# A change to a kernel

A Trainium2 kernel in raw Bass. Each change is traced through the code before it is run; then its result is given, and at the end why.

## The inputs

From the reference program:

~~~python
D_MODEL = 1024
BATCH = 1
SEQ = 512
DEPTH = 2
N_MIXERS = 2
HEAD_DIM = 64
N_HEADS = D_MODEL // HEAD_DIM
N_KV_HEADS = N_HEADS // 4
GROUP = N_HEADS // N_KV_HEADS
Q_DIM = N_HEADS * HEAD_DIM
KV_DIM = N_KV_HEADS * HEAD_DIM
QKV_DIM = Q_DIM + 2 * KV_DIM
WINDOW = 128
BLOCK = 128
ROT_DIM = HEAD_DIM // 4
ROPE_THETA = 500000.0
CONV_CH = D_MODEL
CONV_WIDTH = 31
D_FF = 2816
FFN_RES_WEIGHT = 0.5
NORM_EPS = 1e-6
LN_EPS = 1e-5
N_ATTN_LAYERS = (DEPTH + 1) // 2
N_CONV_LAYERS = DEPTH // 2
kernel_name = "hybrid_swa_sink_conformer_conv_macaron"
_drawn_inputs = setup_inputs
def setup_inputs(seed: int = 0) -> dict:
    key = jax.random.key(seed)
    ks = jax.random.split(key, 20)
    def nrm(k, shape, scale):
        return jax.random.normal(k, shape, jnp.float32) * scale
    na, nc = N_ATTN_LAYERS, N_CONV_LAYERS
    return {
        "x": nrm(ks[0], (BATCH, SEQ, D_MODEL), 1.0),
        "norm_pre": 1.0 + nrm(ks[1], (DEPTH, 3, D_MODEL), 0.05),
        "norm_post": 1.0 + nrm(ks[2], (DEPTH, 3, D_MODEL), 0.05),
        "w_ffn_in": nrm(ks[3], (DEPTH, 2, D_MODEL, 2 * D_FF), D_MODEL ** -0.5),
        "w_ffn_out": nrm(ks[4], (DEPTH, 2, D_FF, D_MODEL), D_FF ** -0.5),
        "attn_w_qkv": nrm(ks[5], (na, D_MODEL, QKV_DIM), D_MODEL ** -0.5),
        "attn_b_qkv": nrm(ks[6], (na, QKV_DIM), 0.02),
        "attn_w_o": nrm(ks[7], (na, Q_DIM, D_MODEL), Q_DIM ** -0.5),
        "attn_b_o": nrm(ks[8], (na, D_MODEL), 0.02),
        "attn_sinks": nrm(ks[9], (na, N_HEADS), 0.5),
        "conv_w_pw1": nrm(ks[10], (nc, D_MODEL, 2 * CONV_CH), D_MODEL ** -0.5),
        "conv_b_pw1": nrm(ks[11], (nc, 2 * CONV_CH), 0.02),
        "conv_w_dw": nrm(ks[12], (nc, CONV_WIDTH, CONV_CH), CONV_WIDTH ** -0.5),
        "conv_b_dw": nrm(ks[13], (nc, CONV_CH), 0.02),
        "conv_ln_g": 1.0 + nrm(ks[14], (nc, CONV_CH), 0.05),
        "conv_ln_b": nrm(ks[15], (nc, CONV_CH), 0.02),
        "conv_w_pw2": nrm(ks[16], (nc, CONV_CH, D_MODEL), CONV_CH ** -0.5),
        "conv_b_pw2": nrm(ks[17], (nc, D_MODEL), 0.02),
    }
def setup_inputs(seed=0):
    import zlib
    import numpy as np
    out = dict(_drawn_inputs(seed))
    spreads = {}
    factors = {'attn_sinks': 3.917, 'conv_b_pw1': 4.851, 'conv_ln_b': 5.182, 'conv_b_pw2': 3.273}
    for name, (base, spread) in spreads.items():
        noise = np.random.default_rng([zlib.crc32(name.encode()), seed]).standard_normal(out[name].shape)
        drawn = base * np.exp(spread * noise) if base else spread * noise
        out[name] = __import__('jax').numpy.asarray(drawn.astype(out[name].dtype))
    for name, factor in factors.items():
        out[name] = (out[name] * factor).astype(out[name].dtype)
    return out
~~~

## The kernel

This version passes the check below. Parts that the changes do not touch are left out, as marked.

~~~python
from contextlib import ExitStack
import numpy as np
import concourse.bass as bass
from concourse import mybir
F32 = mybir.dt.float32
F32R = mybir.dt.float32r
BF16 = mybir.dt.bfloat16
ALU = mybir.AluOpType
ACT = mybir.ActivationFunctionType
AX = mybir.AxisListType
P = 128
D = 1024
T = 512
KD = D // P
FF = 2816
KF = FF // P
FFN_GROUPS = (8, 8, 6)
HEADS, KV, HD = 16, 4, 64
GROUP = HEADS // KV
ROT, THETA = HD // 4, 500000.0
NB = T // P
CW = 31
RING = 4
BLK = 8
SLOT = BLK * P
EPS, LN_EPS = 1e-6, 1e-5
PH = 4
NT = T // PH
GC = P // PH
GROUPS = P // GC
SHIFTS = (CW - 2 + PH) // PH + 1
PAD = SHIFTS - 1
TAPS = SHIFTS * PH
EARLY = 4
SUBS = 6
HALF_WEIGHT = (0, 2, 3, 5)
SWAP = [*range(ROT // 2, ROT), *range(ROT // 2), *range(ROT, 32)]
FFN_SLOTS = 2 * KF + KD * len(FFN_GROUPS)
QKV_SLOTS, DOWN_SLOTS, PW1_SLOTS = 12, KD, 2 * KD
FFN0 = 0
QKV = FFN0 + FFN_SLOTS
WO = QKV + QKV_SLOTS
FFN1 = WO + DOWN_SLOTS
FFN2 = FFN1 + FFN_SLOTS
PW1 = FFN2 + FFN_SLOTS
PW2 = PW1 + PW1_SLOTS
FFN3 = PW2 + DOWN_SLOTS
SLOTS = FFN3 + FFN_SLOTS
COLS, _at = {}, 0
for _name, _n in (("pre", SUBS * KD), ("post", SUBS * KD), ("b_qk", 10), ("b_o", KD), ("b_pw1", 2 * KD),
                  ("ln_g", KD), ("ln_b", KD), ("b_pw2", KD),
                  ("sinks", HEADS), ("b_v", KV * HD)):
    COLS[_name] = _at
    _at += _n
N_COLS = _at
def head_of(cp, b, cc):
    c = 2 * cp + cc
    return (2 * (c // GROUP) + b) * GROUP + c % GROUP
def build_program(nc, stream, xT, cols_in, rope_c, rope_s, ident_in, ident_b_in, mask_in, taps_in, conv_in,
                  u_dram, z_dram, outT):
    ctx = ExitStack()
    with ctx:
        def sb(name, shape, dt=F32):
            return ctx.enter_context(nc.sbuf_tensor(name, shape, dt))
        def sem(name):
            return ctx.enter_context(nc.semaphore(name))
        h = sb("h_resid", [P, KD, T])
        x_hi, x_lo = sb("x_hi", [P, KD, T], F32R), sb("x_lo", [P, KD, T], F32R)
        a_hi, a_lo = sb("a_hi", [P, BLK, T], F32R), sb("a_lo", [P, BLK, T], F32R)
# ... lines 70 to 72 left out
        G, U = sb("gate_tmp", [P, 2, T]), sb("up_tmp", [P, 2, T])
# ... lines 74 to 77 left out
        rc, rs = sb("rope_cos", [P, T]), sb("rope_sin", [P, T])
        ident = sb("ident", [P, P])
        ident_b, mask = sb("ident_b", [P, P], BF16), sb("mask", [P, 2, 2 * P], BF16)
        ones = sb("ones", [P, P])
        eps, tiny = sb("eps", [P, 2]), sb("tiny", [P, 2])
        qT = sb("qT", [P, KD, T])
        kT = sb("kT", [P, 2, T])
        V = sb("V", [P, NB, KV * HD])
        r_col, root_col = sb("r_col", [P, NB]), sb("root_col", [P, NB])
        mx, m_row, neg_m = sb("mx", [P, 2, 4]), sb("m_row", [P, 4]), sb("neg_m", [P, 2, 4])
        sink_in, sink_e = sb("sink_in", [P, 2, 4]), sb("sink_e", [P, 2, 4])
        row_sum, den = sb("row_sum", [P, 2, 4]), sb("den", [P, 4])
        fv = f[:, :, :].rearrange("p a n -> p (a n)")
        prob = [fv[:, i * 1024:(i + 1) * 1024].rearrange("p (j k) -> p j k", j=4) for i in range(2)]
        probT = [fv[:, 2048 + i * 1024:2048 + (i + 1) * 1024].rearrange("p (kb c) -> p kb c", kb=2)
                 for i in range(2)]
        Vf = V[:, :, :].rearrange("p a n -> p (a n)")
        u = [Vf[:, i * T:(i + 1) * T] for i in range(2)]
        ug = sb("u_groups", [P, 2, GROUPS, PAD + NT])
        taps = sb("taps", [P, 2, GROUPS, SHIFTS, PH])
        conv_c = sb("conv_consts", [P, GC + P + KD * GROUPS])
        same_c, same_q, b_dw = conv_c[:, 0:GC], conv_c[:, GC:GC + P], conv_c[:, GC + P:]
        extra = sb("tap_matrix", [P, SHIFTS * P])
        flat = (fv[:, i * SHIFTS * P:(i + 1) * SHIFTS * P] for i in range(KD * T // (SHIFTS * P)))
        mats = [m.rearrange("p (m c q) -> p m c q", m=SHIFTS, c=GC) for m in (*flat, extra[:, :])]
        kf = kT[:, :, :].rearrange("p a n -> p (a n)")
        zg = [z.rearrange("p (g n) -> p g n", g=GROUPS) for z in (kf[:, 0:T], kf[:, T:2 * T], rc[:, :], rs[:, :])]
        zsq = [z.rearrange("p (g n) -> p g n", g=GROUPS) for z in (G[:, 0, :], U[:, 0, :], ss[:, :])]
        m0, dl, var = sb("mean_early", [P, NT]), sb("mean_rest", [P, NT]), sb("var", [P, NT])
        dl_sq, std = m0, var
        early = sq[:, 0, :].rearrange("p (j n) -> p j n", j=EARLY)
        dl_diag, std_diag = G[:, 1, :], U[:, 1, :]
        y = qT
        diag = sq[:, 0, :].rearrange("p (t c) -> p t c", t=NB)
        bank = [ctx.enter_context(nc.psum_tensor(f"bank{i}", [P, T], F32)) for i in range(8)]
        STAT, BCAST = bank[4], bank[5]
        OUT_BANKS = 0, 1, 2, 3
        PE_OUT = len(OUT_BANKS)
        gains = [G[:, :, :].rearrange("p a n -> p (a n)")[:, k * P:(k + 1) * P] for k in range(PE_OUT)]
        def keys(n):
            return 2 * P if n else P
        def scored(out, n):
            return out[:, 0:2 * keys(n)].rearrange("p (c k) -> p c k", c=2)
        def v_out(t):
            return bank[2 + t // 2][:, t % 2 * 2 * P:(t % 2 + 1) * 2 * P]
        s_raw = [sem(f"raw_loaded{i}") for i in range(RING)]
        s_h0 = [sem(f"x_loaded{k}") for k in range(KD)]
        s_const, s_cols = sem("consts_loaded"), sem("cols_loaded")
        s_ones, s_zeros = sem("ones_written"), sem("zeros_written")
        s_hi, s_lo = sem("weight_hi"), sem("weight_lo")
        s_raw0 = [sem(f"first_raw_loaded{i}") for i in range(RING)]
        s_hi0, s_lo0 = sem("first_weight_hi"), sem("first_weight_lo")
        s_mm = sem("slot_multiplied")
        s_mm0, s_evac0 = sem("first_half_multiplied"), sem("first_half_evacuated")
        s_evac = sem("slot_evacuated")
        s_half = sem("post_gain_halved")
        s_xhi, s_x = sem("x_hi_ready"), sem("x_ready")
        s_hsq, s_hacc = sem("h_squared"), sem("h_sq_added")
        s_fsq, s_facc = sem("f_squared"), sem("f_sq_added")
        s_h = sem("h_updated")
        s_stat, s_root, s_diag = sem("sum_sq_done"), sem("root_done"), sem("rms_inverted")
        s_bc, s_rpre = sem("rms_broadcast"), sem("r_pre_ready")
        s_act, s_prod, s_ahi, s_a = sem("gate_activated"), sem("gate_times_up"), sem("a_hi_ready"), sem("a_ready")
        s_dve = sem("vector_chain")
        s_qb, s_rope = sem("qk_biased"), sem("qk_rotated")
        s_v = sem("v_ready")
        s_qk, s_m, s_exp, s_p = sem("scores_ready"), sem("max_ready"), sem("exp_done"), sem("probs_ready")
        s_t, s_ta, s_tb = sem("probs_transposed"), sem("probT_prev"), sem("probT_own")
        s_pv, s_ohi, s_o = sem("pv_done"), sem("o_hi_ready"), sem("o_ready")
        s_sig, s_u = sem("gate_sigmoid"), sem("u_ready")
        s_taps = [sem(f"taps_loaded{i}") for i in range(2)]
        s_ud = [sem(f"u_in_dram{i}") for i in range(2)]
        s_ug = [sem(f"u_groups_loaded{i}") for i in range(2)]
        s_zd = [sem(f"z_in_dram{i}") for i in range(4)]
        s_y = [sem(f"y_loaded{j}") for j in range(KD)]
        s_mat, s_cv, s_zg = sem("tap_matrix_ready"), sem("group_convolved"), sem("z_groups_ready")
        s_early = sem("early_groups_added")
        s_m0mm, s_m0, s_zc = sem("early_mean_summed"), sem("early_mean_ready"), sem("z_centred")
        s_zsq, s_sqmm, s_dlmm = sem("z_squared"), sem("z_sq_summed"), sem("rest_summed")
        s_dl, s_dldiag, s_var = sem("rest_mean_ready"), sem("rest_mean_spread"), sem("var_ready")
        s_lroot, s_ldiag, s_lbc = sem("std_ready"), sem("std_inverted"), sem("mean_and_std_broadcast")
# ... lines 159 to 163 left out
        HALVES = slice(0, T // 2), slice(T // 2, T)
        def col(name, i):
            return cols[:, COLS[name] + i:COLS[name] + i + 1]
        def blk(ring, s, k, width=P):
            return ring[:, s, k * width:(k + 1) * width]
        block = ctx.enter_context(nc.Block())
        @block.sync
        def _(sp):
            def first_slots(half, done):
                at = slice(half * SLOT // 2, (half + 1) * SLOT // 2)
                for s in range(RING):
                    sp.dma_start(raw[:, s, at], stream[s, :, at]).then_inc(done[s], 16)
            def x_chunks(k0, k1):
                for k in range(k0, k1):
                    sp.dma_start(h[:, k, :], xT[k * P:(k + 1) * P, :]).then_inc(s_h0[k], 16)
# ... lines 179 to 184 left out
            def load(n, s):
                sp.wait_ge(s_lo, n + (1 - RING))
                sp.dma_start(raw[:, s, :], stream[bass.ds(n, 1), :, :].rearrange("a p n -> p (a n)")
                             ).then_inc(s_raw[s], 16)
            def loads(turn0, turn1):
                with sp.Fori(turn0, turn1) as i:
                    for s in range(RING):
                        load(RING * i + s, s)
            def by_groups(dram, j):
                return dram[j, :, :].rearrange("(g c) (q n) -> (c q) g n", g=GROUPS, q=PH)
            def load_taps(j):
                if j >= 2:
                    sp.wait_ge(s_mat, GROUPS * (j - 1))
                sp.dma_start(taps[:, j % 2, :, :, :].rearrange("p g m q -> p (g m q)"), taps_in[j, :, :]
                             ).then_inc(s_taps[j % 2], 16)
            def store_u(j):
                sp.wait_ge(s_u, j + 1)
                sp.dma_start(u_dram[j, :, :], u[j % 2]).then_inc(s_ud[j % 2], 16)
            def load_groups(j):
                sp.wait_ge(s_ud[j % 2], 16 * (j // 2 + 1))
                if j >= 2:
                    sp.wait_ge(s_cv, GROUPS * (j - 1))
                sp.dma_start(ug[:, j % 2, :, PAD:], by_groups(u_dram, j)).then_inc(s_ug[j % 2], 16)
            def store_z(j):
                sp.wait_ge(s_zc, j + 1)
                sp.dma_start(by_groups(z_dram, j), zg[j % 4]).then_inc(s_zd[j % 4], 16)
            def load_y(j):
                sp.wait_ge(s_zd[j % 4], 16 * (j // 4 + 1))
                sp.dma_start(y[:, j, :], z_dram[j, :, :]).then_inc(s_y[j], 16)
# ... lines 214 to 243 left out
            for m in range(KD):
                if m < PE_OUT:
                    sp.wait_ge(s_final, m + 1)
                else:
                    sp.wait_ge(s_h, (SUBS - 1) * KD + m - PE_OUT + 1)
                sp.dma_start(outT[m * P:(m + 1) * P, :], h[:, m, :]).then_inc(s_out, 16)
            sp.wait_ge(s_out, 16 * KD)
        @block.gpsimd
        def _(pool):
            pool.wait_ge(s_h0[KD - 1], 16)
            for dst, src in ((ident_b, ident_b_in), (ident, ident_in), (rc, rope_c), (rs, rope_s)):
                pool.dma_start(dst[:, :], src[:, :]).then_inc(s_const, 16)
            pool.dma_start(mask[:, :, :], mask_in[:, :, :]).then_inc(s_const, 16)
            pool.dma_start(conv_c[:, :], conv_in[:, :]).then_inc(s_const, 16)
            for i in range(2):
                nc.gpsimd.memset(ug[:, i, :, 0:PAD], 0.0).then_inc(s_zeros, 1)
        CONSTS = 6 * 16
        @block.tensor
        def _(pe):
            def mm3(out, lw, lx, first, last):
                nc.tensor.matmul(out, lw[0], lx[0], start=first, stop=False)
                nc.tensor.matmul(out, lw[0], lx[1], start=False, stop=False)
                return nc.tensor.matmul(out, lw[1], lx[0], start=False, stop=last)
            def x_block(s, k, last=KD - 1):
                return mm3(bank[s][:, :], (blk(w_hi, s, k), blk(w_lo, s, k)), (x_hi[:, k, :], x_lo[:, k, :]),
                           k == 0, k == last)
            def keep_warm(count, out=7):
                for _ in range(count):
                    nc.tensor.matmul(bank[out][:, :], ident_b[:, :], mask[:, :, :], start=True, stop=True)
            def add_columns(src, first, last, blocks=range(NB)):
                for t in blocks:
                    ins = nc.tensor.matmul(STAT[:, t:t + 1], src[:, t * P:(t + 1) * P], ones[:, 0:1],
                                           start=(first and t == 0), stop=last, skip_group_check=True)
                return ins
            def broadcast():
                return nc.tensor.matmul(BCAST[:, :], ones[:, :], sq[:, 0, :],
                                        start=True, stop=True)
            def four_slots(n0, blocks, hi_ready, lo_ready, before_last, among_last):
                x = {KD: (x_hi, x_lo), -KD: (a_hi, a_lo)}[blocks]
                for k in range(KD - 1):
                    pe.wait_ge(*hi_ready(k))
# ... lines 285 to 304 left out
            def first_body(n0, sub):
                def columns():
                    if sub:
                        pe.wait_ge(s_root, 2 * sub)
                    pe.wait_ge(s_hacc, (KD - 2) * sub + KD - 2)
                    add_columns(f[:, 0, :], True, False)
                    pe.wait_ge(s_hsq, KD * sub + KD)
                    add_columns(f[:, KD - 1, :], False, True).then_inc(s_stat, 1)
                def spread():
                    pe.wait_ge(s_diag, 2 * sub + 1)
                    if sub:
                        pe.wait_ge(s_h, KD * sub)
                    broadcast().then_inc(s_bc, 1)
                four_slots(n0, KD, lambda k: (s_xhi, KD * sub + k + 1), lambda k: (s_x, KD * sub + k + 1),
                           columns, spread)
            def body(n, s):
                pe.wait_ge(s_lo, n + 1)
                pe.wait_ge(s_evac, n + (1 - RING))
                for k in range(KD):
                    last = x_block(s, k)
                last.then_inc(s_mm, 1)
            def bodies(n0, count):
                with pe.Fori(0, count // RING) as i:
                    for s in range(RING):
                        body(RING * i + (n0 + s), s)
            def down_slot(n, s, blocks=KD, ready=None):
                pe.wait_ge(s_lo, n + 1)
                pe.wait_ge(s_evac, n + (1 - RING))
                for k in range(blocks):
                    if ready:
                        pe.wait_ge(*ready(k))
                    last = mm3(bank[s][:, :], (blk(w_hi, s, k), blk(w_lo, s, k)),
                               (a_hi[:, k, :], a_lo[:, k, :]), k == 0, k == blocks - 1)
                last.then_inc(s_mm, 1)
            def last_slot(n, s, blocks=KD):
                pe.wait_ge(s_lo, n + 1)
                pe.wait_ge(s_evac, n + (1 - RING))
                for half, tok in enumerate(HALVES):
                    for k in range(blocks):
                        last = mm3(bank[(6, s)[half]][:, tok], (blk(w_hi, s, k), blk(w_lo, s, k)),
                                   (a_hi[:, k, tok], a_lo[:, k, tok]), k == 0, k == blocks - 1)
                    last.then_inc((s_mm0, s_mm)[half], 1)
            def down(n0, blocks, ready, final):
                turns = KD // RING
                with pe.Fori(0, turns - 1 if final else turns) as i:
                    for s in range(RING):
                        down_slot(RING * i + (n0 + s), s, blocks, ready if s == 0 else None)
                if final:
                    for s in range(RING - 1):
                        down_slot(n0 + KD - RING + s, s, blocks)
                    last_slot(n0 + KD - 1, RING - 1, blocks)
            def post_stat(sub):
# ... lines 357 to 363 left out
                pe.wait_ge(s_fsq, KD * (sub + 1))
                add_columns(sq[:, 1, :], False, True, range(NB // 2, NB)).then_inc(s_stat, 1)
                if sub == SUBS - 1:
                    pe.wait_ge(s_evac, SLOTS)
# ... lines 368 to 375 left out
            def add_residual(k0, k1):
                for k in range(k0, k1):
                    nc.tensor.matmul(bank[OUT_BANKS[k]][:, :], ident[:, :], h[:, k, :], start=True, stop=False)
            def output():
                add_residual(1, PE_OUT)
                pe.wait_ge(s_gain, 1)
                for k in range(PE_OUT):
                    pe.wait_ge(s_fn, k + 1)
                    nc.tensor.matmul(bank[OUT_BANKS[k]][:, :], gains[k], f[:, k, :], start=False, stop=True
                                     ).then_inc(s_sum, 1)
# ... lines 386 to 398 left out
            def qkv(n0, sub):
                first_body(n0, sub)
                pe.wait_ge(s_const, CONSTS)
                for c in range(RING, 10):
                    body(n0 + c, c % RING)
                for half in range(2):
                    n, s = n0 + 10 + half, 2 + half
                    pe.wait_ge(s_lo, n + 1)
                    for t in range(NB):
                        if half == 0 and t % 2 == 0:
                            pe.wait_ge(s_evac, n0 + 7 + t // 2)
                        for kk in range(4):
                            k = 4 * half + kk
                            tok = slice(t * P, (t + 1) * P)
                            w, w_rest = blk(w_hi, s, kk, 2 * P), blk(w_lo, s, kk, 2 * P)
                            passes = (x_hi[:, k, tok], w), (x_hi[:, k, tok], w_rest), (x_lo[:, k, tok], w)
                            for i, (left, right) in enumerate(passes):
                                last = nc.tensor.matmul(v_out(t), left, right, start=(t % 2 == 0 and k == 0 and i == 0),
                                                        stop=(k == KD - 1 and i == 2), skip_group_check=True)
                    last.then_inc(s_mm, 1)
                    if half == 0:
                        scores(0)
                        scores(1)
            def scores(t):
                n, cp = divmod(t, 4)
                if t < 4:
                    pe.wait_ge(s_rope, 2 + 2 * (cp + 1))
                if t == 0:
                    pe.wait_ge(s_rpre, 2)
                if t == 1:
                    pe.wait_ge(s_evac, QKV + 10)
                if t >= 2:
                    pe.wait_ge(s_exp, t - 1)
                for b in range(2):
                    out = bank[(4, 0)[t % 2] + b]
                    nc.tensor.matmul(scored(out, n), ident_b[:, :], mask[:, :, 2 * P - keys(n):],
                                     start=True, stop=False)
                    for cc in range(2):
                        c, half = 2 * cp + cc, slice(b * HD, (b + 1) * HD)
                        last = nc.tensor.matmul(scored(out, n)[:, cc, :],
                                                qT[half, c, n * P:(n + 1) * P],
                                                kT[half, c // GROUP, (n + 1) * P - keys(n):(n + 1) * P],
                                                start=False, stop=(cc == 1))
                last.then_inc(s_qk, 1)
            def attention():
                def transposes(t):
                    if t > NB:
                        pe.wait_ge(s_ta, t - NB)
                    if t:
                        pe.wait_ge(s_tb, t)
                    if t == steps - 2:
                        keep_warm(4)
                    if 0 < t < NB:
                        keep_warm(2)
                    if t == 0:
                        pe.wait_ge(s_rope, 10)
                    pe.wait_ge(s_p, t + 1)
                    for kb in range(0 if t >= NB else 1, 2):
                        for j in range(4):
                            last = nc.tensor.transpose(bank[6 + kb][:, j * P:(j + 1) * P],
                                                       prob[t % 2][:, j, kb * P:(kb + 1) * P], ident[:, :])
                    last.then_inc(s_t, 1)
                def values(t):
                    n, cp = divmod(t, 4)
# ... lines 463 to 471 left out
                    for b in range(2):
                        for kb in range(0 if n else 1, 2):
                            kv = 2 * kc + b
                            last = nc.tensor.matmul(bank[2 + t % 2][b * HD:(b + 1) * HD, 0:2 * P],
                                                    V[:, n - 1 + kb, kv * HD:(kv + 1) * HD],
                                                    probT[t % 2][:, kb, b * 2 * P:(b + 1) * 2 * P],
                                                    start=(kb == (0 if n else 1)), stop=(kb == 1))
                    last.then_inc(s_pv, 1)
                def out_product(k0, k1):
                    for k in range(k0, k1):
# ... lines 482 to 485 left out
                        for s in range(2):
# ... lines 487 to 490 left out
                            if k == KD - 1:
                                last.then_inc(s_mm, 1)
                steps = 4 * NB
                for t in range(steps):
# ... lines 495 to 508 left out
            def convolution(n0, sub):
                def convolve(j):
                    pe.wait_ge(s_ug[j % 2], 16 * (j // 2 + 1))
                    if j == 0:
                        pe.wait_ge(s_zeros, 2)
                    if j >= 2:
                        pe.wait_ge(s_zg, j - 1)
                    for g in range(GROUPS):
                        pe.wait_ge(s_mat, GROUPS * j + g + 1)
                        for m in range(SHIFTS):
                            last = nc.tensor.matmul(bank[6 + j % 2][:, g * NT:(g + 1) * NT],
                                                    mats[g][:, m, :, :].rearrange("p c q -> p (c q)"),
                                                    ug[:, j % 2, g, m:m + NT], start=(m == 0), stop=(m == PAD))
                        last.then_inc(s_cv, 1)
                def sum_groups(out, src, first, last):
                    for g in range(GROUPS):
                        ins = nc.tensor.matmul(out[:, 0:NT], same_q, src[:, g, :], start=(first and g == 0),
                                               stop=(last and g == GROUPS - 1))
                    return ins
                def sum_early():
                    pe.wait_ge(s_rpre, sub + 1)
                    for j in range(EARLY):
                        pe.wait_ge(s_early, j + 1)
                        last = nc.tensor.matmul(BCAST[:, 0:NT], same_q, early[:, j, :], start=(j == 0),
                                                stop=(j == EARLY - 1))
                    last.then_inc(s_m0mm, 1)
                def sum_rest(j):
                    pe.wait_ge(s_zc, j + 1)
                    sum_groups(BCAST, zg[j % 4], j == EARLY, j == KD - 1).then_inc(s_dlmm, 1)
                def sum_squares(j):
                    if j == 0:
                        pe.wait_ge(s_root, 2 * sub + 1)
                    pe.wait_ge(s_zsq, j + 1)
                    sum_groups(STAT, zsq[j % 3], j == 0, j == KD - 1).then_inc(s_sqmm, 1)
# ... lines 543 to 566 left out
            def layer_norm():
                pe.wait_ge(s_dldiag, 1)
                nc.tensor.matmul(bank[6][:, :], ones[:, :], dl_diag, start=True, stop=True).then_inc(s_lbc, 1)
                keep_warm(8, out=5)
                pe.wait_ge(s_ldiag, 1)
                nc.tensor.matmul(bank[7][:, :], ones[:, :], std_diag, start=True, stop=True).then_inc(s_lbc, 1)
                keep_warm(11, out=5)
                four_slots(PW2, -KD, lambda k: (s_zhi, k + 1), lambda k: (s_zlo, k + 1),
                           lambda: None, lambda: None)
                for s in range(RING - 1):
                    down_slot(PW2 + RING + s, s)
                last_slot(PW2 + KD - 1, RING - 1)
# ... lines 579 to 591 left out
        def _(act):
            def next_slot(n, s, turn):
                act.wait_ge(s_raw[s], 16 * turn + 32)
                act.wait_ge(s_mm, n + 1)
                nc.scalar.activation(w_hi[:, s, :], raw[:, s, :], ACT.Copy).then_inc(s_hi, 1)
            def x_chunk(sub, k):
                nc.scalar.activation(x_hi[:, k, :], h[:, k, :], ACT.Copy, scale=col("pre", sub * KD + k)
                                     ).then_inc(s_xhi, 1)
                nc.scalar.activation(f[:, k, :], h[:, k, :], ACT.Square).then_inc(s_hsq, 1)
            def root_of(stat_count):
                act.wait_ge(s_stat, stat_count)
                if stat_count > 1:
                    act.wait_ge(s_diag, stat_count - 1)
                nc.scalar.activation(root_col[:, :], STAT[:, 0:NB], ACT.Sqrt, bias=eps[:, 0:1], scale=1.0 / D
                                     ).then_inc(s_root, 1)
            def keep_r_pre(sub):
                act.wait_ge(s_bc, 2 * sub + 1)
                nc.scalar.activation(r_pre[:, :], BCAST[:, :], ACT.Copy).then_inc(s_rpre, 1)
            def sqrt_table():
                nc.scalar.activation(tiny[:, 0:1], eps[:, 0:1], ACT.Sqrt)
            def pair_steps(n, s, turn, q, chunk, first=False):
                if not first:
                    next_slot(n, s, turn)
                act.wait_ge(s_evac, n + 1)
                g = G[:, (s // 2) % 2, :]
                nc.scalar.activation(g, g, ACT.Silu).then_inc(s_act, 1)
                act.wait_ge(s_prod, q + 1)
                nc.scalar.activation(a_hi[:, chunk, :], U[:, (s // 2) % 2, :], ACT.Copy).then_inc(s_ahi, 1)
                next_slot(n + 1, s + 1, turn)
# ... lines 621 to 646 left out
            def boundary(sub, n0):
                root_of(2 * sub + 2)
                if sub == SUBS - 1:
                    for k in range(PE_OUT):
                        ins = nc.scalar.activation(gains[k], ident[:, :], ACT.Copy, scale=col("post", sub * KD + k))
                    ins.then_inc(s_gain, 1)
                    for k in range(PE_OUT):
                        act.wait_ge(s_sum, k + 1)
                        nc.scalar.activation(h[:, k, :], bank[OUT_BANKS[k]][:, :], ACT.Copy).then_inc(s_final, 1)
                    return
                next_slot(n0 - 1, RING - 1, n0 // RING - 1)
                for k in range(KD):
                    act.wait_ge(s_h, KD * sub + k + 1)
                    x_chunk(sub + 1, k)
                root_of(2 * sub + 3)
                next_slot(n0, 0, n0 // RING)
                keep_r_pre(sub + 1)
            def ffn(n0, index, sub):
                n, q = n0, KF * index
                for g, chunks in enumerate(FFN_GROUPS):
                    if g == 0:
                        for p in range(2):
                            pair_steps(n + 2 * p, 2 * p, n // RING, q + p, p, first=(p == 0))
                    with act.Fori(1 if g == 0 else 0, 2 * chunks // RING) as i:
                        for p in range(2):
                            pair_steps(RING * i + (n + 2 * p), 2 * p, i + n // RING, 2 * i + (q + p),
                                       bass.ds(2 * i + p, 1))
                    n += 2 * chunks
                    down(n, sub if g == len(FFN_GROUPS) - 1 else None)
                    n += KD
                    q += chunks
                boundary(sub, n0 + FFN_SLOTS)
            def qkv(n0):
                for c in range(QKV_SLOTS):
                    n, s = n0 + c, c % RING
                    if 1 <= c < RING:
                        next_slot(n, s, n // RING)
                    if 1 <= c <= 10:
                        act.wait_ge(s_evac, n)
                        dst = kT[:, c - 1, :] if c <= 2 else qT[:, c - 3, :]
                        nc.scalar.activation(dst, G[:, (c - 1) % 2, :], ACT.Identity, bias=col("b_qk", c - 1)
                                             ).then_inc(s_qb, 1)
                    if c == QKV_SLOTS - 1:
                        exps(0)
                        exps(1)
                    if c >= RING:
                        next_slot(n, s, n // RING)
            def exps(t):
                act.wait_ge(s_m, t + 1)
                if t >= 2:
                    act.wait_ge(s_t, t - 1)
                for b in range(2):
                    for cc in range(2):
                        j = 2 * b + cc
                        nc.scalar.activation(prob[t % 2][:, j, 2 * P - keys(t // 4):],
                                             scored(bank[(4, 0)[t % 2] + b], t // 4)[:, cc, :], ACT.Exp,
                                             bias=neg_m[:, t % 2, j:j + 1], scale=HD ** -0.5,
                                             accum_out=row_sum[:, t % 2, j:j + 1])
                nc.scalar.activation(sink_e[:, t % 2, :], sink_in[:, t % 2, :], ACT.Exp).then_inc(s_exp, 1)
            def attention():
                def copy_prev(t):
                    act.wait_ge(s_t, t + 1)
                    if t >= 2:
                        act.wait_ge(s_pv, t - 1)
                    nc.scalar.activation(probT[t % 2][:, 0, :], bank[6][:, :], ACT.Copy).then_inc(s_ta, 1)
                def out_hi(t):
                    n, cp = divmod(t, 4)
                    act.wait_ge(s_pv, t + 1)
                    nc.scalar.activation(a_hi[:, 2 * cp:2 * cp + 2, n * P:(n + 1) * P],
                                         bank[2 + t % 2][:, 0:2 * P].rearrange("p (c q) -> p c q", c=2), ACT.Copy
                                         ).then_inc(s_ohi, 1)
# ... lines 718 to 727 left out
                def square(j):
                    act.wait_ge(s_zc, j + 1)
                    if j >= 3:
                        act.wait_ge(s_sqmm, j - 2)
                    nc.scalar.activation(zsq[j % 3], zg[j % 4], ACT.Square).then_inc(s_zsq, 1)
# ... lines 733 to 784 left out
        def _(dve):
            chain = [0]
            def link(ins):
                chain[0] += 1
                ins.then_inc(s_dve, 1)
                dve.wait_ge(s_dve, chain[0])
            def next_slot(n, s):
                dve.wait_ge(s_hi, n + RING + 1)
                nc.vector.tensor_tensor(w_lo[:, s, :], raw[:, s, :], w_hi[:, s, :].bitcast(F32), ALU.subtract
                                        ).then_inc(s_lo, 1)
            def on_diagonals(done):
                link(nc.vector.reciprocal(r_col[:, :], root_col[:, :]))
                nc.vector.tensor_tensor(diag, ident[:, None, :].broadcast_to([P, NB, P]),
                                        r_col[:, :, None].broadcast_to([P, NB, P]), ALU.mult).then_inc(done, 1)
            def invert(count):
                dve.wait_ge(s_root, count)
                if count > 1:
                    dve.wait_ge(s_bc, count - 1)
                on_diagonals(s_diag)
            def x_lo_of(sub, k):
                dve.wait_ge(s_xhi, KD * sub + k + 1)
                nc.vector.scalar_tensor_tensor(out=x_lo[:, k, :], in0=h[:, k, :], scalar=col("pre", sub * KD + k),
                                               in1=x_hi[:, k, :].bitcast(F32), op0=ALU.mult, op1=ALU.subtract
                                               ).then_inc(s_x, 1)
            def add_h_square(sub, k):
                dve.wait_ge(s_hsq, KD * sub + k + 1)
                if k > 1:
                    dve.wait_ge(s_hacc, (KD - 2) * sub + k - 1)
                nc.vector.tensor_tensor(f[:, 0, :], f[:, 0, :], f[:, k, :], ALU.add).then_inc(s_hacc, 1)
            def scale_to(dst, s, n, rpre=None):
                dve.wait_ge(s_mm, n + 1)
                if rpre:
                    dve.wait_ge(s_rpre, rpre)
                nc.vector.tensor_tensor(dst, bank[s][:, :], r_pre[:, :], ALU.mult).then_inc(s_evac, 1)
            def pair_steps(n, s, q, chunk, rpre, first=False):
                p = (s // 2) % 2
# ... lines 821 to 825 left out
                dve.wait_ge(s_act, q + 1)
                nc.vector.tensor_tensor(U[:, p, :], U[:, p, :], G[:, p, :], ALU.mult).then_inc(s_prod, 1)
                dve.wait_ge(s_ahi, q + 1)
                nc.vector.tensor_tensor(a_lo[:, chunk, :], U[:, p, :], a_hi[:, chunk, :].bitcast(F32), ALU.subtract
                                        ).then_inc(s_a, 1)
                next_slot(n + 1, s + 1)
            def to_f(b, m, how, tok=slice(0, T)):
                if how == "set":
                    return nc.vector.tensor_copy(f[:, m, tok], bank[b][:, tok])
                if how == "add":
                    return nc.vector.tensor_tensor(f[:, m, tok], bank[b][:, tok], f[:, m, tok], ALU.add)
                return nc.vector.tensor_scalar(f[:, m, tok], bank[b][:, tok], col(how, m), None, ALU.add)
            def evacuate(n, s, m, how):
                dve.wait_ge(s_mm, n + 1)
                to_f(s, m, how).then_inc(s_evac, 1)
            def add_f_square(sub, m):
                dve.wait_ge(s_fsq, KD * sub + m + 1)
                if m > 1:
                    dve.wait_ge(s_facc, (KD - 2) * sub + m - 1)
                nc.vector.tensor_tensor(ss[:, :], ss[:, :], sq[:, m % 2, :], ALU.add).then_inc(s_facc, 1)
# ... lines 846 to 868 left out
            def boundary(sub, n0):
                invert(2 * sub + 2)
                if sub < SUBS - 1:
                    next_slot(n0 - 1, RING - 1)
                dve.wait_ge(s_bc, 2 * sub + 2)
                def normalise(k):
                    nc.vector.tensor_tensor(f[:, k, :], f[:, k, :], BCAST[:, :], ALU.mult).then_inc(s_dve, 1)
                    chain[0] += 1
                def add_residual(k):
                    dve.wait_ge(s_dve, chain[0])
                    nc.vector.scalar_tensor_tensor(out=h[:, k, :], in0=f[:, k, :], scalar=col("post", sub * KD + k),
                                                   in1=h[:, k, :], op0=ALU.mult, op1=ALU.add).then_inc(s_h, 1)
                if sub == SUBS - 1:
                    for k in range(PE_OUT):
                        nc.vector.tensor_tensor(f[:, k, :], f[:, k, :], BCAST[:, :], ALU.mult).then_inc(s_fn, 1)
                    for k in range(PE_OUT, KD, 2):
                        normalise(k)
                        normalise(k + 1)
                        add_residual(k)
                        add_residual(k + 1)
                    return
                for k in range(KD):
                    normalise(k)
                    if k:
                        x_lo_of(sub + 1, k - 1)
                    add_residual(k)
                    if k >= 2:
                        add_h_square(sub + 1, k - 1)
                x_lo_of(sub + 1, KD - 1)
                invert(2 * sub + 3)
                next_slot(n0, 0)
            def ffn(n0, index, sub):
                n, q = n0, KF * index
                for g, chunks in enumerate(FFN_GROUPS):
                    if g == 0:
                        for p in range(2):
                            pair_steps(n + 2 * p, 2 * p, q + p, p, sub + 1, first=(p == 0))
                    with dve.Fori(1 if g == 0 else 0, 2 * chunks // RING) as i:
                        for p in range(2):
                            pair_steps(RING * i + (n + 2 * p), 2 * p, 2 * i + (q + p), bass.ds(2 * i + p, 1),
                                       sub + 1)
                    n += 2 * chunks
                    down(n, "add" if g else "set", sub if g == len(FFN_GROUPS) - 1 else None)
                    n += KD
                    q += chunks
                boundary(sub, n0 + FFN_SLOTS)
            def qkv(n0):
                dve.wait_ge(s_const, CONSTS)
                def rotate(c):
                    x = kT[:, c, :] if c < 2 else qT[:, c - 2, :]
                    dve.wait_ge(s_qb, c + 1)
                    link(nc.vector.stream_shuffle(U[:, 0, :], x, SWAP))
                    nc.vector.tensor_tensor(U[:, 0, :], U[:, 0, :], rs[:, :], ALU.mult)
                    link(nc.vector.tensor_tensor(U[:, 1, :], x, rc[:, :], ALU.mult))
                    nc.vector.tensor_tensor(x, U[:, 0, :], U[:, 1, :], ALU.add).then_inc(s_rope, 1)
                    dve.wait_ge(s_rope, c + 1)
                after = {4: (0, 1), 5: (2, 3), 6: (4, 5), 7: (6,), 8: (7,), 9: (8,), 10: (9,)}
                for c in range(QKV_SLOTS):
                    n, s = n0 + c, c % RING
                    if c == QKV_SLOTS - 1:
                        maxima(0)
                        maxima(1)
                        normalise(0)
                    elif c:
                        next_slot(n, s)
                    if c < 10:
                        if c >= 2:
                            dve.wait_ge(s_qb, c - 1)
                        scale_to(G[:, c % 2, :], s, n, 2)
                    for j in after.get(c, ()):
                        rotate(j)
                dve.wait_ge(s_mm, n0 + QKV_SLOTS)
                for t in range(NB):
                    nc.vector.scalar_tensor_tensor(out=V[:, t, :], in0=v_out(t),
                                                   scalar=r_col[:, t:t + 1],
                                                   in1=cols[:, COLS["b_v"]:COLS["b_v"] + 2 * P],
                                                   op0=ALU.mult, op1=ALU.add).then_inc(s_evac if t % 2 else s_v, 1)
            def maxima(t):
                n, cp = divmod(t, 4)
# ... lines 948 to 961 left out
            def normalise(t):
                i = t % 2
                dve.wait_ge(s_exp, t + 1)
                link(nc.vector.tensor_tensor(den[:, :], row_sum[:, i, :], sink_e[:, i, :], ALU.add))
                link(nc.vector.reciprocal(den[:, :], den[:, :]))
                for j in range(4):
                    at = slice(2 * P - keys(t // 4), 2 * P)
                    ins = nc.vector.tensor_scalar(prob[i][:, j, at], prob[i][:, j, at], den[:, j:j + 1], None,
                                                  ALU.mult)
                ins.then_inc(s_p, 1)
            def attention():
                def copy_own(t):
                    dve.wait_ge(s_t, t + 1)
                    if t >= 2:
                        dve.wait_ge(s_pv, t - 1)
                    nc.vector.tensor_copy(probT[t % 2][:, 1, :], bank[7][:, :]).then_inc(s_tb, 1)
                def out_lo(t):
                    n, cp = divmod(t, 4)
                    at = slice(2 * cp, 2 * cp + 2), slice(n * P, (n + 1) * P)
                    dve.wait_ge(s_ohi, t + 1)
                    nc.vector.tensor_tensor(a_lo[:, at[0], at[1]],
                                            bank[2 + t % 2][:, 0:2 * P].rearrange("p (c q) -> p c q", c=2),
                                            a_hi[:, at[0], at[1]].bitcast(F32), ALU.subtract).then_inc(s_o, 1)
# ... lines 985 to 995 left out
            def conv(n0):
                def gate(j):
                    if j >= 2:
                        dve.wait_ge(s_ud[j % 2], 16 * (j // 2))
                    dve.wait_ge(s_sig, j + 1)
                    nc.vector.scalar_tensor_tensor(out=u[j % 2].rearrange("p (q n) -> p n q", q=PH),
                                                   in0=U[:, j % 2, :].rearrange("p (n q) -> p n q", q=PH),
                                                   scalar=col("b_pw1", j),
                                                   in1=G[:, j % 2, :].rearrange("p (n q) -> p n q", q=PH),
                                                   op0=ALU.add, op1=ALU.mult).then_inc(s_u, 1)
                def matrices(j):
                    shape = [P, SHIFTS, GC, PH]
                    dve.wait_ge(s_taps[j % 2], 16 * (j // 2 + 1))
                    for g in range(GROUPS):
                        if j:
                            dve.wait_ge(s_cv, GROUPS * (j - 1) + g + 1)
                        nc.vector.tensor_tensor(mats[g], same_c[:, None, :, None].broadcast_to(shape),
                                                taps[:, j % 2, g, :, None, :].broadcast_to(shape), ALU.mult
                                                ).then_inc(s_mat, 1)
                def biased(j):
                    dve.wait_ge(s_cv, GROUPS * (j + 1))
                    if j >= 4:
                        dve.wait_ge(s_zd[j % 4], 16)
                        dve.wait_ge(s_zsq, j - 3)
                    if j - 4 >= EARLY:
                        dve.wait_ge(s_dlmm, j - 4 - EARLY + 1)
                    nc.vector.tensor_tensor(zg[j % 4], bank[6 + j % 2][:, :].rearrange("p (g n) -> p g n", g=GROUPS),
                                            b_dw[:, GROUPS * j:GROUPS * (j + 1), None].broadcast_to([P, GROUPS, NT]),
                                            ALU.add).then_inc(s_zg, 1)
                def centre(j):
                    dve.wait_ge(s_zg, j + 1)
                    nc.vector.tensor_tensor(zg[j % 4], zg[j % 4], m0[:, None, :].broadcast_to([P, GROUPS, NT]),
                                            ALU.subtract).then_inc(s_zc, 1)
                def on_phases(out, v, done):
                    nc.vector.tensor_tensor(out.rearrange("p (q n) -> p q n", q=PH),
                                            ident[:, 0:PH, None].broadcast_to([P, PH, NT]),
                                            v[:, None, :].broadcast_to([P, PH, NT]), ALU.mult).then_inc(done, 1)
                for j in range(KD):
                    for e in range(2):
# ... lines 1035 to 1064 left out
                dve.wait_ge(s_dlmm, KD - EARLY)
                nc.vector.tensor_scalar(dl[:, :], BCAST[:, 0:NT], 1.0 / D, None, ALU.mult).then_inc(s_dl, 1)
                dve.wait_ge(s_dl, 1)
                on_phases(dl_diag, dl, s_dldiag)
# ... lines 1069 to 1076 left out
                for m in range(KD):
# ... lines 1078 to 1081 left out
                    if m == 0:
                        dve.wait_ge(s_lbc, 2)
                    nc.vector.tensor_tensor(y[:, m, :], y[:, m, :], bank[7][:, :], ALU.mult).then_inc(s_z, 1)
                    if m:
                        z_lo_of(m - 1)
                z_lo_of(KD - 1)
            def z_lo_of(m):
                dve.wait_ge(s_zhi, m + 1)
                nc.vector.tensor_tensor(a_lo[:, m, :], f[:, m, :], a_hi[:, m, :].bitcast(F32), ALU.subtract
                                        ).then_inc(s_zlo, 1)
# ... lines 1092 to 1124 left out
def up_slots(w):
    n = w.shape[1] // P
    return w.reshape(KD, P, n, P).transpose(2, 1, 0, 3).reshape(n, P, SLOT)
def down_slots(w):
    k = w.shape[0] // P
    out = np.zeros((KD, P, BLK, P), w.dtype)
    out[:, :, :k] = w.reshape(k, P, KD, P).transpose(2, 1, 0, 3)
    return out.reshape(KD, P, SLOT)
def ffn_slots(w_in, w_out):
    pairs = np.stack([up_slots(w_in[:, :FF]), up_slots(w_in[:, FF:])], 1)
    parts, c = [], 0
    for chunks in FFN_GROUPS:
        parts.append(pairs[c:c + chunks].reshape(2 * chunks, P, SLOT))
        parts.append(down_slots(w_out[c * P:(c + chunks) * P]))
        c += chunks
    return parts
# ... lines 1141 to 1144 left out
    rc, rs = np.ones((P, T), np.float32), np.zeros((P, T), np.float32)
# ... lines 1146 to 1152 left out
    mask = np.repeat(np.where(band, 0.0, -1e30).astype(np.float32)[:, None], 2, 1)
    return rc, rs, np.eye(P, dtype=np.float32), mask
def tap_places(w):
    out = np.zeros((KD, GC, PH, GROUPS, SHIFTS, PH), w.dtype)
    w = w.reshape(CW, KD, GROUPS, GC)
    for m in range(SHIFTS):
        for p in range(PH):
            for q in range(PH):
                tap = CW - 1 + PH * (m - PAD) + p - q
                if 0 <= tap < CW:
                    out[:, :, p, :, m, q] = w[tap].transpose(0, 2, 1)
    return out.reshape(KD, P, GROUPS * TAPS)
def group_tables():
    i = np.arange(P)
    same_c = (i[:, None] // PH == np.arange(GC)[None, :]).astype(np.float32)
    same_q = (i[:, None] % PH == i[None, :] % PH).astype(np.float32)
    return same_c, same_q
def kernel(x, norm_pre, norm_post, w_ffn_in, w_ffn_out, attn_w_qkv, attn_b_qkv, attn_w_o, attn_b_o, attn_sinks,
# ... lines 1171 to 1188 left out
    def cols(v):
        return v.reshape(-1, P).T
# ... lines 1191 to 1195 left out
    rc, rs, ident, mask = tables()
# ... lines 1197 to 1204 left out
    args = [nc.dram_tensor(n, a.shape, mybir.dt.from_np(a.dtype), kind="ExternalInput").ap() for n, a in ins.items()]
    out = nc.dram_tensor("outT", (D, T), F32, kind="ExternalOutput").ap()
    scratch = [nc.dram_tensor(n, (KD, P, T), F32).ap() for n in ("u_scratch", "z_scratch")]
# ... lines 1208 to 1211 left out
~~~

## The check

Each version is built for the chip and then run in the instruction-level simulator with its race detector on. The run must end, and the outputs must be finite and agree with the reference within bounds. A version can fail by a data race, a semaphore race, a deadlock, NaN or inf, wrong values, a read of memory that it has not written, or a refusal by the build. The simulator fills memory that was never written with NaN and refuses most reads of bytes that still belong to an earlier tile.

## Change 1, to the kernel above

~~~diff
--- before.py
+++ after.py
@@ -34,7 +34,6 @@
 EARLY = 4
 SUBS = 6
 HALF_WEIGHT = (0, 2, 3, 5)
-SWAP = [*range(ROT // 2, ROT), *range(ROT // 2), *range(ROT, 32)]
 FFN_SLOTS = 2 * KF + KD * len(FFN_GROUPS)
 QKV_SLOTS, DOWN_SLOTS, PW1_SLOTS = 12, KD, 2 * KD
 FFN0 = 0
@@ -98,6 +97,7 @@
         conv_c = sb("conv_consts", [P, GC + P + KD * GROUPS])
         same_c, same_q, b_dw = conv_c[:, 0:GC], conv_c[:, GC:GC + P], conv_c[:, GC + P:]
         extra = sb("tap_matrix", [P, SHIFTS * P])
+        swapped = extra[:, 0:2 * T].rearrange("p (i n) -> p i n", i=2)
         flat = (fv[:, i * SHIFTS * P:(i + 1) * SHIFTS * P] for i in range(KD * T // (SHIFTS * P)))
         mats = [m.rearrange("p (m c q) -> p m c q", m=SHIFTS, c=GC) for m in (*flat, extra[:, :])]
         kf = kT[:, :, :].rearrange("p a n -> p (a n)")
@@ -140,6 +140,7 @@
         s_act, s_prod, s_ahi, s_a = sem("gate_activated"), sem("gate_times_up"), sem("a_hi_ready"), sem("a_ready")
         s_dve = sem("vector_chain")
         s_qb, s_rope = sem("qk_biased"), sem("qk_rotated")
+        s_swap = [sem(f"qk_swapped{i}") for i in range(2)]
         s_v = sem("v_ready")
         s_qk, s_m, s_exp, s_p = sem("scores_ready"), sem("max_ready"), sem("exp_done"), sem("probs_ready")
         s_t, s_ta, s_tb = sem("probs_transposed"), sem("probT_prev"), sem("probT_own")
@@ -257,6 +258,7 @@
             pool.dma_start(conv_c[:, :], conv_in[:, :]).then_inc(s_const, 16)
             for i in range(2):
                 nc.gpsimd.memset(ug[:, i, :, 0:PAD], 0.0).then_inc(s_zeros, 1)
+            nc.gpsimd.memset(swapped[:, :, :], 0.0).then_inc(s_zeros, 1)
         CONSTS = 6 * 16
         @block.tensor
         def _(pe):
@@ -430,12 +432,12 @@
                 if t >= 2:
                     pe.wait_ge(s_exp, t - 1)
                 for b in range(2):
-                    out = bank[(4, 0)[t % 2] + b]
-                    nc.tensor.matmul(scored(out, n), ident_b[:, :], mask[:, :, 2 * P - keys(n):],
+                    nc.tensor.matmul(scored(bank[(4, 0)[t % 2] + b], n), ident_b[:, :], mask[:, :, 2 * P - keys(n):],
                                      start=True, stop=False)
-                    for cc in range(2):
+                for cc in range(2):
+                    for b in range(2):
                         c, half = 2 * cp + cc, slice(b * HD, (b + 1) * HD)
-                        last = nc.tensor.matmul(scored(out, n)[:, cc, :],
+                        last = nc.tensor.matmul(scored(bank[(4, 0)[t % 2] + b], n)[:, cc, :],
                                                 qT[half, c, n * P:(n + 1) * P],
                                                 kT[half, c // GROUP, (n + 1) * P - keys(n):(n + 1) * P],
                                                 start=False, stop=(cc == 1))
@@ -676,6 +678,16 @@
                     n += KD
                     q += chunks
                 boundary(sub, n0 + FFN_SLOTS)
+            def swap(c, x):
+                act.wait_ge(s_qb, c + 1)
+                if c == 0:
+                    act.wait_ge(s_zeros, 3)
+                if c >= 2:
+                    act.wait_ge(s_rope, c - 1)
+                half = ROT // 2
+                for o in range(0, P, HD):
+                    act.dma_start(swapped[o:o + half, c % 2, :], x[o + half:o + ROT, :]).then_inc(s_swap[c % 2], 16)
+                    act.dma_start(swapped[o + half:o + ROT, c % 2, :], x[o:o + half, :]).then_inc(s_swap[c % 2], 16)
             def qkv(n0):
                 for c in range(QKV_SLOTS):
                     n, s = n0 + c, c % RING
@@ -686,6 +698,7 @@
                         dst = kT[:, c - 1, :] if c <= 2 else qT[:, c - 3, :]
                         nc.scalar.activation(dst, G[:, (c - 1) % 2, :], ACT.Identity, bias=col("b_qk", c - 1)
                                              ).then_inc(s_qb, 1)
+                        swap(c - 1, dst)
                     if c == QKV_SLOTS - 1:
                         exps(0)
                         exps(1)
@@ -916,9 +929,8 @@
                 dve.wait_ge(s_const, CONSTS)
                 def rotate(c):
                     x = kT[:, c, :] if c < 2 else qT[:, c - 2, :]
-                    dve.wait_ge(s_qb, c + 1)
-                    link(nc.vector.stream_shuffle(U[:, 0, :], x, SWAP))
-                    nc.vector.tensor_tensor(U[:, 0, :], U[:, 0, :], rs[:, :], ALU.mult)
+                    dve.wait_ge(s_swap[c % 2], 64 * (c // 2 + 1))
+                    nc.vector.tensor_tensor(U[:, 0, :], swapped[:, c % 2, :], rs[:, :], ALU.mult)
                     link(nc.vector.tensor_tensor(U[:, 1, :], x, rc[:, :], ALU.mult))
                     nc.vector.tensor_tensor(x, U[:, 0, :], U[:, 1, :], ALU.add).then_inc(s_rope, 1)
                     dve.wait_ge(s_rope, c + 1)
~~~

### Trace

1. The hunks, in order.
- `SWAP` is removed.
- `swapped` is a new view, `extra[:, 0:2 * T]`, shape [128, 2, 512] fp32, aliasing `mats[3]`.
- Two new semaphores, `s_swap[0]` and `s_swap[1]`.
- GpSimd memsets `swapped` to 0 and adds a third increment of `s_zeros`.
- `scores`: both mask matmuls come first, then the loop is `cc` outer, `b` inner; banks 4, 5 or 0, 1.
- ScalarE gets `swap(c, x)`: waits on `s_qb`, `s_zeros`, `s_rope`, then four SBUF-to-SBUF DMAs into `swapped[:, c % 2, :]`, each adding 16 to `s_swap[c % 2]`.
- ScalarE `qkv` calls `swap(c - 1, dst)` after each bias activation.
- VectorE `rotate` loses the `s_qb` wait and the linked shuffle, waits on `s_swap`, and reads `swapped`.

2. Space and aliasing. `SHIFTS = (31 - 2 + 4) // 4 + 1 = 9`, so `extra` has 1152 columns and the view takes 1024. `flat` yields 4096 // 1152 = 3 views, so `extra` is `mats[3]`. `matrices(j)` rewrites `mats[g]` whole on VectorE, after the last `rotate`, which ends on `dve.wait_ge(s_rope, c + 1)`. The DMA writes precede it through `s_swap` and the memset through `s_zeros`, 3 on ScalarE. No SBUF is added.

3. Values of the swap. `ROT = 16`, `half = 8`, `o` is 0 and 64. The DMAs write partitions 0-7 from 8-15, 8-15 from 0-7, 64-71 from 72-79, 72-79 from 64-71. Each is fp32 to fp32, no cast, from the ACT queue, with the partitions in dim 0: a legal plain copy. The other partitions hold the memset's 0, so the read is of written bytes; they multiply `rs`, which starts as `np.zeros`. The fill of `rs` in `tables` is left out.

4. `s_swap` counts. Four DMAs of 16 make 64 per call. Slot 0: c = 0 waits 64, c = 4 waits 192, c = 8 waits 320. Slot 1: c = 1 waits 64, c = 9 waits 320. Can a later call fill an earlier count? `swap(c)` for c ≥ 2 waits `s_rope >= c - 1`, the increment of `rotate(c - 2)`, which comes after that rotate's `s_swap` wait. Only one group of four is in flight per semaphore, and the wait is its full total.

5. Reuse of a slot and of `x`. The overwrite of `swapped[:, c % 2, :]` follows `rotate(c - 2)`'s add, which follows its `link`, so the earlier read is done. The DMA reads `x` after `act.wait_ge(s_qb, c + 1)`. `rotate(c)` reads and overwrites `x` only after the swap completes, which also carries the removed `s_qb` wait. The removed `link` ordered the shuffle's write of `U[:, 0, :]`; the first write is now the multiply, and the previous rotate's read of `U` is covered by its closing `s_rope` wait. For `rotate(0)`, the `s_swap` wait follows ScalarE's earlier reads of `U` in its stream. The add still reads `U[:, 0, :]` after the `link` on the second multiply, as before.

6. `s_zeros`. It now gets three increments, all from GpSimd: two `ug` memsets, then `swapped`. `act.wait_ge(s_zeros, 3)` needs all three. `pe.wait_ge(s_zeros, 2)` in `convolve(0)` is unchanged. By then TensorE has waited on `s_rope` in `scores`, which follows swap 0, which follows the value 3, so both `ug` memsets are complete whichever increments arrived first.

7. Can the new ScalarE waits on `s_rope` close a cycle? Write n0 = QKV = 68; `n0 % RING = 0`. At slot c ScalarE waits `s_evac >= n0 + c` (VectorE `scale_to(c - 1)`), biases chunk c - 1, then `swap(c - 1)` needs `rotate(c - 3)` when c ≥ 3. VectorE at slot c runs `next_slot`, waiting `s_hi >= n0 + c + 5`, then `s_qb >= c - 1`, `scale_to(c)`, then the rotates of `after`, the first at c = 4.

8. The meaning of the `s_hi` count. ScalarE `next_slot(n, ...)` waits `s_mm >= n + 1` and converts slot n + 4; VectorE `next_slot(n, s)` waits `s_hi >= n + RING + 1`. The matching numbers make it the copy of ScalarE's `next_slot(n)`. The first slots are left out, but `boundary` shows the same pairing: both engines call `next_slot(n0 - 1, ...)` and `next_slot(n0, 0...)`.

9. The first trips.
- ScalarE c = 1: `next_slot(69)`, bias 0, `swap(0)`, needs only `s_qb` 1 and `s_zeros` 3.
- c = 2: `next_slot(70)`, bias 1, `swap(1)`, no `s_rope` wait.
- c = 3: `next_slot(71)` first (`1 <= c < RING`), `s_evac >= 71`, bias 2, so `s_qb` = 3, then `swap(2)`: `act.wait_ge(s_rope, 1)`, which is `rotate(0)`.
- VectorE c = 0 to 3: `next_slot` for 69, 70, 71 is met by those copies; `scale_to` 0 to 3 run, c = 3 needing `s_qb >= 2`. No rotate is issued, since `after` has no key below 4.

10. The trip c = 4. VectorE enters `elif c: next_slot(72, 0)` and waits `dve.wait_ge(s_hi, 77)`, the copy of ScalarE's `next_slot(72, ...)`. ScalarE issues that at the end of its c = 4 under `if c >= RING: next_slot(n, s, n // RING)`. ScalarE has not reached c = 4: its sequencer is held in c = 3 at `s_rope >= 1`. `s_hi` stands at 76 after `next_slot(71)`. `rotate(0)` comes after `next_slot(72, 0)` and `scale_to(4)` in VectorE's order, and `rotate` holds the only increment of `s_rope`. ScalarE waits for `rotate(0)`; `rotate(0)` sits behind a wait on a ScalarE copy that sits behind that same wait. The passing version had no ScalarE wait on `s_rope`, so the cycle is new, and it is fixed by program order on both engines.

11. TensorE meanwhile runs `body(72, 0)` to `body(75, 3)` as far as `s_evac` allows; `body(76, 0)` needs `s_lo >= 77` and never gets it. `scores(0)` comes after slot 78 and is not reached.

12. `scores`, briefly. Each bank still receives its `start=True` mask matmul first and two disjoint `cc` column ranges after it; `stop` still falls on `cc == 1`. The Trainium skill, "TensorE: Matmul & The Clock Gate", states that matmuls start and end in program order, so `s_qk` on `last` covers all six. The two row halves, partitions 0-63 and 64-127, now alternate but write different banks, which the Trainium skill, "PSUM — Partial Sum Buffer", requires of different row tiles that write at the same time. The waits ahead are unchanged.

13. Weighing. Space, operands, `s_swap` counts, slot reuse and the `scores` order close on printed lines. The unchanged wait on `s_zeros` at 2 is ordered and lies in the convolution, far later. The cycle of step 10 holds on every schedule and is met in the QKV phase of the first layer, before any score is computed. The forecast is a deadlock: ScalarE at `s_rope >= 1` in `swap(2)`, VectorE at `s_hi >= 77`.

Verdict before the run: it deadlocks (chance of passing: 3 in 100).

### Result

The version deadlocked.

~~~text
DeadlockException: Deadlock detected!
simulate(): machine quiescent with 6 timeline(s) still parked — deadlock:
  Core 0: DVE waits for ACT, ACT waits for DVE.
  The program has branches, so an instruction said to be still to come may never run.
  Core 0: DVE is stuck at I-9190 (TensorTensor, kernel.py:806): weight_hi (Sem116) is 76 and must be >= 77. ACT I-7005 (Activation, kernel.py:598) would add 1, but comes 11 instructions after I-6991, where ACT is stuck; 131 more instructions would add to it.
  Core 0: ACT is stuck at I-6991 (DMACopy, kernel.py:689): qk_rotated (Sem147) is 0 and must be >= 1. DVE I-9199 (TensorTensor, kernel.py:935) would add 1, but comes 5 instructions after I-9190, where DVE is stuck; 9 more instructions would add to it.
  Core 0: PL is stuck at I-11701 (EventSemaphore, just after kernel.py:261): barrier_Pool_Activation_PE_DVE_SP_gather (Sem96) is 0 and must be >= 4. SP I-11698 (Drain, just after kernel.py:250) would add 1, but comes 98 instructions after I-11704, where SP is stuck; 3 more instructions would add to it.
  Core 0: SP is stuck at I-11704 (FusedRegOps, just before kernel.py:188): weight_lo (Sem117) is 76 and must be >= 77. DVE I-9190 (TensorTensor, kernel.py:806) would add 1, but DVE is stuck at it; 131 more instructions would add to it.
  Core 0: PE is stuck at I-1561 (EventSemaphore, just before kernel.py:266): weight_lo (Sem117) is 76 and must be >= 77. DVE I-9190 (TensorTensor, kernel.py:806) would add 1, but DVE is stuck at it; 131 more instructions would add to it.
~~~

## Trying a fix

Step 10's cycle: DVE is stuck at `weight_hi` 76 of 77, ACT at `qk_rotated` 0 of 1. A repair must keep waits on `s_rope` out of ScalarE's stream. GpSimd, idle after its memsets, can issue the swaps and leave both engines' schedules alone.

~~~diff
--- before.py
+++ after.py
@@ -260,4 +260,16 @@
                 nc.gpsimd.memset(ug[:, i, :, 0:PAD], 0.0).then_inc(s_zeros, 1)
             nc.gpsimd.memset(swapped[:, :, :], 0.0).then_inc(s_zeros, 1)
+            def swap(c, x):
+                pool.wait_ge(s_qb, c + 1)
+                if c == 0:
+                    pool.wait_ge(s_zeros, 3)
+                if c >= 2:
+                    pool.wait_ge(s_rope, c - 1)
+                half = ROT // 2
+                for o in range(0, P, HD):
+                    pool.dma_start(swapped[o:o + half, c % 2, :], x[o + half:o + ROT, :]).then_inc(s_swap[c % 2], 16)
+                    pool.dma_start(swapped[o + half:o + ROT, c % 2, :], x[o:o + half, :]).then_inc(s_swap[c % 2], 16)
+            for c in range(10):
+                swap(c, kT[:, c, :] if c < 2 else qT[:, c - 2, :])
         CONSTS = 6 * 16
         @block.tensor
@@ -679,14 +691,4 @@
                     q += chunks
                 boundary(sub, n0 + FFN_SLOTS)
-            def swap(c, x):
-                act.wait_ge(s_qb, c + 1)
-                if c == 0:
-                    act.wait_ge(s_zeros, 3)
-                if c >= 2:
-                    act.wait_ge(s_rope, c - 1)
-                half = ROT // 2
-                for o in range(0, P, HD):
-                    act.dma_start(swapped[o:o + half, c % 2, :], x[o + half:o + ROT, :]).then_inc(s_swap[c % 2], 16)
-                    act.dma_start(swapped[o + half:o + ROT, c % 2, :], x[o:o + half, :]).then_inc(s_swap[c % 2], 16)
             def qkv(n0):
                 for c in range(QKV_SLOTS):
@@ -699,5 +701,4 @@
                         nc.scalar.activation(dst, G[:, (c - 1) % 2, :], ACT.Identity, bias=col("b_qk", c - 1)
                                              ).then_inc(s_qb, 1)
-                        swap(c - 1, dst)
                     if c == QKV_SLOTS - 1:
                         exps(0)
~~~

ScalarE no longer waits on `s_rope`, so it reaches `next_slot(72, ...)` and lifts `s_hi` to 77. GpSimd's `swap(2)` waits for `rotate(0)`, which needs only `swap(0)`, and every later swap waits two rotates back. The totals of 64 per swap and the fences on `x`, `U` and `swapped` stay. The remaining risk is a fault later in the kernel that the deadlock hid; the printed orders speak against one. Chance of passing: 90 in 100.

The patched version passed the check.

The run bears out the cycle and the move to GpSimd; the patched version was not run on a chip. The patch cures the fault and keeps both slots; it gives up issuing the swaps from ScalarE's queue. "A repair must keep waits on `s_rope` out of ScalarE's stream" is too strong: `after` could call `rotate(0)` at c = 2 and the later rotates in step. "needs only `swap(0)`" holds among swaps; `next_slot(72, 0)` and `scale_to(4)` also precede it.

## Why change 1 failed

Engine streams block in program order, so a wait is safe only if nothing ahead of its increment, on the engine that gives it, needs, directly or through a third engine, what the waiting engine issues later. Before the change, `rotate` waited on another engine only through `s_qb`, and ScalarE's `qkv` never waited on `s_rope`. A chip would hang too (not run): the Trainium skill, "Debugging Trainium Hangs", lists unsatisfiable semaphore waits as a cause.

The trace in hindsight. Steps 9 and 10 decided it, and the message bears them out. Step 8 inferred the `s_hi` count while the first slots were left out; the printed 76 confirms it. Step 11's stop on `s_lo >= 77` matches `weight_lo` 76, though the message does not name `body(76, 0)` (likely). Step 3 rested on the left-out fill of `rs`; the patched version keeps the zeroed buffers and the same DMA slices, and its pass supports the step in the simulator. It also keeps the two slots, the `s_swap` counts, `scores` and `pe.wait_ge(s_zeros, 2)`, so the pass supports steps 4, 5, 6 and 12 together, with GpSimd in ScalarE's place as the engine that issues the swaps. No hunk was run alone.

To carry over. When a change adds a wait on one engine for an increment that another gives, follow the other engine's stream up to that increment. Check every wait before it against the instructions that the first engine issues after the new wait, and follow a wait on a third engine through that engine's stream in the same way.
